# A change to a kernel

A Trainium2 kernel in Tile for eight cores. Each change is traced through the code before it is run; then its result is given, and at the end why.

## The inputs

From the reference program:

~~~python
D_MODEL = 1024
BATCH = 1
SEQ = 128
DEPTH = 2
DEC_BATCH = 1
DEC_SEQ = 128
PAST_LEN = 128
GRID_W = 64
N_MIXERS = 2
N_ATTN_LAYERS = (DEPTH + N_MIXERS - 1) // N_MIXERS
N_CONV_LAYERS = DEPTH // N_MIXERS
N_HEADS = 8
HEAD_DIM = 64
V_DIM = 2 * HEAD_DIM
ROPE_THETA = 10000.0
Q_BLOCK = 128
CONV_WIDTH = 31
N_EXPERTS = 16
N_GROUPS = 4
EXPERTS_PER_GROUP = N_EXPERTS // N_GROUPS
TOP_K = 2
D_EXPERT = 512
EPS = 1e-6
kernel_name = 'hybrid_diffattn_conformer_moe_prefix_dit_step'
~~~

The reference program's inputs, by name, type and shape, before any split over the cores:

~~~text
x_prompt: bfloat16 [1, 128, 1024]
x_sample: bfloat16 [1, 128, 1024]
cache_k: bfloat16 [1, 1, 128, 8, 128]
cache_v: bfloat16 [1, 1, 128, 8, 128]
c: bfloat16 [1, 1024]
c_ctx: bfloat16 [1024]
norm1_g: bfloat16 [2, 1024]
norm2_g: bfloat16 [2, 1024]
ada_w: bfloat16 [2, 1024, 6144]
ada_b: bfloat16 [2, 6144]
attn_w_qkv: bfloat16 [1, 1024, 3072]
attn_w_o: bfloat16 [1, 1024, 1024]
attn_lambda_q1: bfloat16 [1, 64]
attn_lambda_k1: bfloat16 [1, 64]
attn_lambda_q2: bfloat16 [1, 64]
attn_lambda_k2: bfloat16 [1, 64]
attn_subln_g: bfloat16 [1, 128]
conv_w_pw1: bfloat16 [1, 1024, 2048]
conv_b_pw1: bfloat16 [1, 2048]
conv_w_dw: bfloat16 [1, 31, 1024]
conv_b_dw: bfloat16 [1, 1024]
conv_ln_g: bfloat16 [1, 1024]
conv_ln_b: bfloat16 [1, 1024]
conv_w_pw2: bfloat16 [1, 1024, 1024]
conv_b_pw2: bfloat16 [1, 1024]
router_w: bfloat16 [1024, 16]
router_bias: bfloat16 [16]
moe_w_gate: bfloat16 [2, 16, 1024, 512]
moe_w_up: bfloat16 [2, 16, 1024, 512]
moe_w_down: bfloat16 [2, 16, 512, 1024]
final_norm_g: bfloat16 [1024]
~~~

## The kernel

This version passes the check below. Parts that the changes do not touch are left out, as marked.

~~~python
import math
import numpy as np
import concourse.bass as bass
import ml_dtypes
from concourse import mybir
ALL = ("core_a", "core_b", "hbm")
RG = [list(range(8))]
BF = mybir.dt.bfloat16
F32 = mybir.dt.float32
ACT = mybir.ActivationFunctionType
ALU = mybir.AluOpType
AX = mybir.AxisListType
EPS = 1e-6
def input_shard_spec():
    return {
        "x_prompt": (None, ALL, None),
        "x_sample": (None, ALL, None),
        "cache_k": (None, None, None, ALL, None),
        "cache_v": (None, None, None, ALL, None),
        "ada_w": (None, None, ALL),
        "ada_b": (None, ALL),
        "conv_w_dw": (None, None, ALL),
# ... lines 23 to 27 left out
def _rope_consts():
    t = np.arange(128)
    row, col = (t // 64).astype(np.float32), (t % 64).astype(np.float32)
# ... lines 31 to 33 left out
    C = np.zeros((128, 128), np.float32)
    S = np.zeros((128, 128), np.float32)
    R = np.zeros((128, 128), np.float32)
# ... lines 37 to 39 left out
        S[d] = sin[:, ax, f]
# ... lines 41 to 45 left out
def _bcast(ap, shape):
    return ap.broadcast_to(shape)
def kernel(tc, ins, outs):
# ... lines 49 to 56 left out
    thr_np = np.broadcast_to(np.tile(thr.reshape(1, 16), (1, 4)), (32, 64)).copy()
# ... lines 58 to 67 left out
    cf_d = nc.inline_tensor(cf_np, name="ropecs")
# ... lines 69 to 71 left out
    with es:
        W = es.enter_context(tc.sbuf_pool(name="W", bufs=1))
        P = es.enter_context(tc.sbuf_pool(name="P", bufs=1))
        PS = es.enter_context(tc.psum_pool(name="PS", bufs=2))
        def ps_misc(shape, dt, name):
            return PS.tile(shape, dt, name=name, tag="misc", bufs=2)
        def ps_gu(shape, dt, name):
            return PS.tile(shape, dt, name=name, tag="gu", bufs=3)
        ps_w = PS.tile([128, 512], F32, name="ps_w", tag="warm", bufs=1)
        def warm(n, after, w, cols=512):
            with tc.issue_after(after.ins):
                for _ in range(n):
                    nc.tensor.matmul(ps_w[:, 0:cols], lhsT=w[:, 0:128], rhs=w[:, 0:cols], start=True, stop=True)
        def ps_y(shape, dt, name):
            return PS.tile(shape, dt, name=name, tag="y", bufs=2)
        SYNC = mybir.DependencyInfo(mybir.DependencyClass.Sync, mybir.DependencyReason.DATA)
        NOSYNC = mybir.DependencyInfo(mybir.DependencyClass.NoSync, mybir.DependencyReason.DATA)
        bulk_q = []
        gates = []
        def gate(inst):
            gates.append(inst)
        def bulk(dst, src, depth=3):
            d = nc.sync.dma_start(out=dst, in_=src)
            if not bulk_q:
                for f in (first[0], first[2]):
                    tc.add_manual_dep(d.ins, f.ins.name, NOSYNC, reason="order")
            if bulk_q:
                tc.add_manual_dep(d.ins, bulk_q[-1].ins.name, NOSYNC, reason="order")
            if len(bulk_q) >= depth:
                tc.add_manual_dep(d.ins, bulk_q[-depth].ins.name, SYNC, reason="depth")
            while gates:
                tc.add_manual_dep(d.ins, gates.pop().ins.name, SYNC, reason="gate")
            bulk_q.append(d)
        nat = P.tile([128, 1024], BF, name="nat")
        nc.vector.memset(nat[64:128, :], 0.0)
        x_nat = nat[0:32, :]
        pp = P.tile([128, 4, 32], BF, name="pp")
        nc.vector.memset(pp[:], 0.0)
        cond_r = P.tile([16, 128], BF, name="cond_r")
        cb = P.tile([128, 192], BF, name="cb")
# ... lines 112 to 119 left out
        tabl = P.tile([1, 2], F32, name="tabl")
        nc.vector.memset(tabl[:], 0.0)
        cf = P.tile([128, 512], F32, name="cf")
        Ct, St, rotT = cf[:, 0:128], cf[:, 128:256], cf[:, 256:384]
        thr_t, tmc = cf[0:32, 416:480], cf[0:64, 480:512]
        tri = cb[0:32, 128:192]
        VA = P.tile([45, 128], BF, name="VA")
        VB = P.tile([66, 128], BF, name="VB")
        vrow = {}
        off = [0, 45]
        def vload(t, name, src, n, eng=nc.sync):
            V = (VA, VB)[t]
            base = (0, 45)[t]
            eng.dma_start(out=V[off[t] - base : off[t] - base + n, :], in_=src)
            vrow[name] = off[t]
            off[t] += n
        nc.scalar.activation(out=tabl[:], in_=tabl[:], func=ACT.Tanh)
        ada = [W.tile([128, 8, 768], BF, name=f"ada{l}", tag=f"ada{l}") for l in range(2)]
        adav = [ins["ada_w"][l].rearrange("(k p) n -> p k n", p=128) for l in range(2)]
        for k in range(0, 8, 2):
            bulk(ada[0][:, k : k + 2, :], adav[0][:, k : k + 2, :], depth=8)
            if k == 2:
                vload(0, "ada_b", ins["ada_b"][:, :].rearrange("l (j p) -> (l j) p", p=128), 12)
# ... lines 143 to 145 left out
        wqkv = W.tile([128, 8, 3, 128], BF, name="wqkv", tag="wqkv")
        qkvv = ins["attn_w_qkv"][0].rearrange("(k p) (c n) -> p k c n", p=128, c=3)
        def load_qkv(c):
            for h in range(2):
                bulk(wqkv[:, 4 * h : 4 * h + 4, c, :], qkvv[:, 4 * h : 4 * h + 4, c, bass.ds(pid * 128, 128)])
        load_qkv(0)
        load_qkv(1)
        ck = P.tile([128, 128], BF, name="ck")
        cv = P.tile([128, 128], BF, name="cv")
        lamr = P.tile([1, 256], BF, name="lamr")
        def load_sq(w, src, ks=range(8)):
            v = src.rearrange("(k p) n -> p k n", p=128)
            for k in ks:
                bulk(w[:, k, :], v[:, k, :])
        wg, wu, wd = {}, {}, {}
        def load_gu(l, e):
            tg = "A" if (l, e) in ((0, 0), (1, 1)) else f"{l}{e}"
            wg[l, e] = W.tile([128, 8, 512], BF, name=f"wg{l}{e}", tag="wg" + tg)
            wu[l, e] = W.tile([128, 8, 512], BF, name=f"wu{l}{e}", tag="wu" + tg)
            gv = ins["moe_w_gate"][l, e].rearrange("(k p) n -> p k n", p=128)
            uv = ins["moe_w_up"][l, e].rearrange("(k p) n -> p k n", p=128)
            for w, v in ((wg[l, e], gv), (wu[l, e], uv)):
                for k in range(0, 8, 2):
                    bulk(w[:, k : k + 2, :], v[:, k : k + 2, :])
        def load_d(l, e):
            tg = "A" if (l, e) in ((0, 0), (1, 1)) else f"{l}{e}"
            wd[l, e] = W.tile([128, 4, 1024], BF, name=f"wd{l}{e}", tag="wd" + tg)
            dv = ins["moe_w_down"][l, e].rearrange("(k p) n -> p k n", p=128)
            for k in range(4):
                bulk(wd[l, e][:, k, :], dv[:, k, :])
        ones_d = P.tile([128, 128], BF, name="ones_d")
        nc.vector.memset(ones_d[:], 1.0 / 1024.0)
        ones_f = P.tile([1, 128], F32, name="ones_f")
        nc.vector.memset(ones_f[:], 1.0)
        mhalf = P.tile([128, 2], F32, name="mhalf")
        nc.vector.memset(mhalf[:], -0.5)
        ones32 = P.tile([32, 128], BF, name="ones32")
        nc.vector.memset(ones32[:], 0.5)
        ysbB = [P.tile([128, 1024], BF, name=f"ysbB{l}") for l in range(2)]
        for l in range(2):
            nc.gpsimd.memset(ysbB[l][:], 0.0)
        upad = P.tile([128, 2, 158], BF, name="upad")
        nc.vector.memset(upad[:], 0.0)
        def allgather(dst, src, pattern, stream):
            with tc.collective(replica_groups=RG, shared_outs=[dst], sems=1, stream=stream) as cc:
                (recv,) = cc.sems
                inc = cc.remote_dma_broadcast_einops(dst, src, remote_sem=recv, repeat=pattern)
                cc.wait_inc(recv, inc, acquire=[dst])
        def alltoall(dst, src, pattern, stream):
            with tc.collective(replica_groups=RG, shared_outs=[dst], sems=1, stream=stream) as cc:
                (recv,) = cc.sems
                inc = cc.remote_dma_broadcast_einops(dst, src, remote_sem=recv, rearrange=pattern)
                cc.wait_inc(recv, inc, acquire=[dst])
        def load_small():
            nc.sync.dma_start(out=ck[:], in_=ins["cache_k"][0, 0, :, 0, :])
            nc.sync.dma_start(out=cv[:], in_=ins["cache_v"][0, 0, :, 0, :])
            for i, n in enumerate(["attn_lambda_q1", "attn_lambda_q2", "attn_lambda_k1", "attn_lambda_k2"]):
                nc.sync.dma_start(out=lamr[:, 64 * i : 64 * i + 64], in_=ins[n][:, :])
        ps_c = ps_misc([128, 16], BF, "ps_c")
        nc.tensor.transpose(ps_c[:], cond_r[:], ident[0:16, 0:16])
        condf = P.tile([128, 8, 2], F32, name="condf")
        cth = P.tile([128, 8, 2], F32, name="cth")
# ... lines 208 to 210 left out
        condT = P.tile([128, 8, 2, 2], BF, name="condT")
# ... lines 212 to 215 left out
        def modulation(l):
            ps = ps_misc([128, 6, 2, 2], F32, f"ps_mod{l}")
            for k in range(8):
                for j in range(6):
                    mod_mm = nc.tensor.matmul(
                        ps[:, j].rearrange("p c s -> p (c s)"), lhsT=ada[l][:, k, 128 * j : 128 * j + 128],
                        rhs=condT[:, k].rearrange("p c s -> p (c s)"), start=(k == 0 and j == 0), stop=(k == 7 and j == 5),
                    )
            own = P.tile([128, 6, 2], F32, name=f"mod_own{l}")
            b = VT[:, vrow["ada_b"] + 6 * l : vrow["ada_b"] + 6 * l + 6]
            nc.vector.scalar_tensor_tensor(
                out=own[:], in0=ps[:, :, 0, :], scalar=0.5, in1=b.unsqueeze(2).broadcast_to([128, 6, 2]),
                op0=ALU.mult, op1=ALU.add,
            )
            own_i = nc.vector.scalar_tensor_tensor(
                out=own[:], in0=ps[:, :, 1, :], scalar=0.5, in1=own[:], op0=ALU.mult, op1=ALU.add
            )
            if l == 0:
                warm(16, mod_mm, ada[0][:, 7, :])
                gate(own_i)
                load_qkv(2)
                load_small()
            return own
        def share_mod(l, own):
            al = P.tile([128, 8, 6, 2], F32, name=f"mod_all{l}")
            allgather(al[:].rearrange("p r j s -> p r (j s)"), own[:].rearrange("p j s -> p (j s)"), "R p f -> S p R f", f"mod{l}")
            m = al[:].rearrange("p r j s -> p (r j) s")
            res = []
            for n, (gname, c) in enumerate([("n1g", 1), ("n2g", 4)]):
                A = P.tile([128, 8, 2], F32, name=f"modA{l}_{n}")
                g = VT[:, vrow[gname] + 8 * l : vrow[gname] + 8 * l + 8]
                i = nc.vector.scalar_tensor_tensor(
                    out=A[:], in0=m[:, 8 * c : 8 * c + 8, :], scalar=1.0,
                    in1=g.unsqueeze(2).broadcast_to([128, 8, 2]), op0=ALU.add, op1=ALU.mult,
                )
                res.append(A)
            mod_i.append(i)
            mods.append(dict(
                A1=res[0][:], B1=m[:, 0:8, :], G1=m[:, 16:24, :],
                A2=res[1][:], B2=m[:, 24:32, :], G2=m[:, 40:48, :],
            ))
# ... lines 257 to 259 left out
        xT = P.tile([128, 8, 32], F32, name="xT0", tag="x", bufs=2)
        nc.vector.tensor_copy(out=xT[:], in_=ps_x[:])
        eye128 = P.tile([128, 128], F32, name="eye128")
        nc.gpsimd.tensor_copy(out=eye128[:], in_=ident)
        VT = P.tile([128, 111], F32, name="VT")
        def transpose_V(t):
            V, lo, n = ((VA, 0, 45), (VB, 45, 66))[t]
            ps_v = ps_misc([128, n], BF, f"ps_v{t}")
            nc.tensor.transpose(ps_v[:], V[:], ident[0:n, 0:n])
            nc.vector.tensor_copy(out=VT[:, lo : lo + n], in_=ps_v[:])
        eye_ms = P.tile([32, 32], F32, name="eye_ms")
        nc.vector.tensor_scalar(out=eye_ms[:], in0=ident[0:32, 0:32], scalar1=1.0 / 1024, scalar2=None, op0=ALU.mult)
        eye_f = P.tile([32, 32], F32, name="eye_f")
        nc.vector.tensor_copy(out=eye_f[:], in_=ident[0:32, 0:32])
        grams, junks = [], []
        def rstd_tok(xt, tag):
            ps = ps_misc([32, 32], F32, "ps_ss" + tag)
            for k in range(8):
                gram = nc.tensor.matmul(ps[:], lhsT=xt[:, k, :], rhs=xt[:, k, :], start=(k == 0), stop=(k == 7))
            grams.append(gram)
            junk = P.tile([32, 32], F32, name="junk" + tag, tag="junk")
            ms = P.tile([32, 1], F32, name="ms" + tag, tag="ms")
            junks.append(nc.vector.scalar_tensor_tensor(
                out=junk[:], in0=ps[:], scalar=1024.0 * EPS, in1=eye_ms[:], op0=ALU.add, op1=ALU.mult,
                accum_out=ms[:],
            ))
            rs = P.tile([32, 1], F32, name="rs" + tag, tag="rs_tok")
            nc.gpsimd.tensor_tensor(out=rs[:], in0=ms[:], in1=mhalf[0:32, 0:1], op=ALU.pow)
            return rs
        rb_mm = []
        def rstd_T(xt, tag, rs=None):
            rs = rstd_tok(xt, tag) if rs is None else rs
            ps = ps_misc([128, 32], F32, "ps_rb" + tag)
            rb_mm.append(nc.tensor.matmul(ps[:], lhsT=rs[:].broadcast_to([32, 128]), rhs=eye_f[:], start=True, stop=True))
            return ps
        def b4(ap):
            return ap.unsqueeze(3).broadcast_to([128, 8, 2, 16])
        def v4(t):
            return t[:].rearrange("p k (s i) -> p k s i", s=2)
        def modulate_T(xt, A, B, tag, rs=None):
            ps = rstd_T(xt, tag, rs)
            t = P.tile([128, 8, 32], F32, name="ht" + tag, tag="ht")
            nc.vector.tensor_tensor(out=v4(t), in0=v4(xt), in1=b4(A), op=ALU.mult)
            t2 = P.tile([128, 8, 32], F32, name="xn" + tag, tag="xn")
            nc.vector.tensor_tensor(
                out=t2[:], in0=t[:], in1=ps[:].unsqueeze(1).broadcast_to([128, 8, 32]), op=ALU.mult
            )
            hb = P.tile([128, 8, 32], BF, name="hb" + tag, tag="hb", bufs=2)
            hb_i = nc.vector.tensor_tensor(out=v4(hb), in0=v4(t2), in1=b4(B), op=ALU.add)
            return t2, hb, hb_i
        ps_r0 = rstd_T(xT, "l0a")
        xr = P.tile([128, 8, 32], F32, name="xr", tag="xn")
        nc.vector.tensor_tensor(
            out=xr[:], in0=xT[:], in1=ps_r0[:].unsqueeze(1).broadcast_to([128, 8, 32]), op=ALU.mult
        )
        transpose_V(0)
        share_mod(0, modulation(0))
        M = mods[0]
        h1f = P.tile([128, 8, 32], F32, name="h1f", tag="ht")
        h1a = P.tile([128, 8, 32], F32, name="h1a", tag="rt")
        h1o = [P.tile([128, 8, 32], BF, name=f"h1o{p}") for p in range(2)]
        h1r = W.tile([128, 2, 8, 8, 32], BF, name="h1r", tag="wd10")
# ... lines 322 to 325 left out
        for p in range(2):
            allgather(
                h1r[:, p].rearrange("p r k t -> p r (k t)"), h1o[p][:].rearrange("p k t -> p (k t)"),
                "R p f -> S p R f", f"h1{p}",
            )
        gate(lo_i)
        nc.sync.dma_start(out=cf[:], in_=cf_d[:, :])
        wo = W.tile([128, 8, 1024], BF, name="wo", tag="wo")
        load_sq(wo, ins["attn_w_o"][0])
        rw_b = P.tile([128, 8, 16], BF, name="rw_b")
        nc.sync.dma_start(out=rw_b[:], in_=ins["router_w"][:, :].rearrange("(k p) e -> p k e", p=128))
        rbias_b = P.tile([32, 16], BF, name="rbias_b")
        nc.sync.dma_start(out=rbias_b[:], in_=ins["router_bias"][:].unsqueeze(0).broadcast_to([32, 16]))
# ... lines 339 to 351 left out
        assert off == [45, 111]
        load_gu(0, 1)
        with tc.issue_after(lo_i.ins):
            lprod = P.tile([1, 2, 64], F32, name="lprod")
            nc.vector.tensor_tensor(
                out=lprod[:].rearrange("p a b -> p (a b)"), in0=lamr[:, 0:128], in1=lamr[:, 128:256], op=ALU.mult
            )
            lsum = P.tile([1, 2], F32, name="lsum")
            nc.vector.tensor_reduce(out=lsum[:], in_=lprod[:], axis=AX.X, op=ALU.add)
            lexp = P.tile([1, 2], F32, name="lexp")
            nc.scalar.activation(out=lexp[:], in_=lsum[:], func=ACT.Exp)
            nlam1 = P.tile([1, 1], F32, name="nlam1")
            lam_init = 0.8 - 0.6 * math.exp(0.0)
            nc.vector.tensor_scalar(
                out=nlam1[:], in0=lexp[:, 1:2], scalar1=lexp[:, 0:1], scalar2=lam_init, op0=ALU.subtract, op1=ALU.subtract
            )
            ps_l = ps_misc([128, 1], F32, "ps_l")
            nc.tensor.matmul(ps_l[:], lhsT=ones_f[:], rhs=nlam1[:], start=True, stop=True)
            nlam = P.tile([128, 1], F32, name="nlam")
            nc.vector.tensor_copy(out=nlam[:], in_=ps_l[:])
            ps_ck = ps_misc([128, 128], BF, "ps_ck")
            nc.tensor.transpose(ps_ck[:], ck[:], ident)
            ckT = P.tile([128, 128], F32, name="ckT")
            nc.vector.tensor_copy(out=ckT[:], in_=ps_ck[:])
        ps_qk = [ps_gu([128, 8, 2, 16], F32, f"ps_qk{c}") for c in range(2)]
        ps_vt = ps_gu([128, 8, 2, 16], F32, "ps_vt")
        for part in range(2):
            for k in range(8):
                for c in range(2):
                    nc.tensor.matmul(
                        ps_qk[c][:].rearrange("p r s i -> p r (s i)"), lhsT=wqkv[:, k, c, :], rhs=h1r[:, part, :, k, :],
                        start=(part == 0 and k == 0), stop=(part == 1 and k == 7),
                    )
        qk = P.tile([128, 2, 2, 128], F32, name="qk")
        for c in range(2):
            for s, eng in ((1, nc.vector.tensor_copy), (0, nc.scalar.copy)):
                eng(
                    out=qk[:, c, s, :].rearrange("p (r i) -> p r i", r=8),
                    in_=ps_qk[c][:].rearrange("p r s i -> p s r i")[:, s],
                )
        ps_rot = ps_misc([128, 2, 128], F32, "ps_rot")
        for c in range(2):
            rot_i = nc.tensor.matmul(ps_rot[:, c, :], lhsT=rotT, rhs=qk[:, c, 1, :], start=True, stop=True)
        kv_nat = P.tile([128, 2, 128], BF, name="kv_nat")
        v_lat = P.tile([128, 128], BF, name="v_lat")
        with tc.issue_after(rot_i.ins):
            for k in range(8):
                nc.tensor.matmul(
                    ps_vt[:].rearrange("p r s i -> p r (s i)"), lhsT=wqkv[:, k, 2, :], rhs=h1r[:, 0, :, k, :],
                    start=(k == 0), stop=(k == 7),
                )
        vt = P.tile([128, 2, 8, 16], BF, name="vt")
        nc.scalar.copy(out=vt[:], in_=ps_vt[:].rearrange("p r s i -> p s r i"))
# ... lines 405 to 407 left out
        nc.scalar.copy(out=kv_nat[:, 1, :], in_=ps_vn[:, 0, :])
        nc.scalar.copy(out=v_lat[:], in_=ps_vn[:, 1, :])
        rc = P.tile([128, 2, 128], F32, name="rc", tag="ht")
# ... lines 411 to 413 left out
        rs = P.tile([128, 2, 128], F32, name="rs", tag="rt")
# ... lines 415 to 417 left out
        qkr = P.tile([128, 2, 128], F32, name="qkr", tag="xn")
        nc.vector.tensor_tensor(out=qkr[:], in0=rc[:], in1=rs[:], op=ALU.add)
        def softmax(s, maps, n):
            mx = P.tile([128, 2], F32, name=f"mx{s}")
            nmx = P.tile([128, 2], F32, name=f"nmx{s}")
            sm = P.tile([128, 2], F32, name=f"sm{s}")
            rr = P.tile([128, 2], F32, name=f"rr{s}")
            ee = P.tile([128, 2, n, 128], BF, name=f"ee{s}")
            for m in range(2):
                nc.vector.tensor_reduce(out=mx[:, m : m + 1], in_=maps[m], axis=AX.XY, op=ALU.max)
                nc.vector.tensor_scalar(
                    out=nmx[:, m : m + 1], in0=mx[:, m : m + 1], scalar1=-0.125, scalar2=None, op0=ALU.mult
                )
                nc.scalar.activation(
                    out=ee[:, m], in_=maps[m], func=ACT.Exp, bias=nmx[:, m : m + 1], scale=0.125,
                    accum_out=sm[:, m : m + 1],
                )
            aa = P.tile([128, n, 128], BF, name=f"aa{s}")
            a0 = P.tile([128, n, 128], F32, name=f"a0{s}")
            nc.vector.reciprocal(out=rr[:, 0:1], in_=sm[:, 0:1])
            nc.vector.tensor_scalar(out=a0[:], in0=ee[:, 0], scalar1=rr[:, 0:1], scalar2=None, op0=ALU.mult)
            nc.vector.reciprocal(out=rr[:, 1:2], in_=sm[:, 1:2])
            nc.vector.tensor_scalar(out=rr[:, 1:2], in0=rr[:, 1:2], scalar1=nlam[:], scalar2=None, op0=ALU.mult)
            nc.vector.scalar_tensor_tensor(
                out=aa[:], in0=ee[:, 1], scalar=rr[:, 1:2], in1=a0[:], op0=ALU.mult, op1=ALU.add
            )
            ps_a = (ps_gu if s else ps_misc)([128, n, 128], BF, f"ps_a{s}")
            for b in range(n):
                nc.tensor.transpose(ps_a[:, b, :], aa[:, b, :], ident)
            aT = P.tile([128, n, 128], BF, name=f"aT{s}")
            nc.vector.tensor_copy(out=aT[:], in_=ps_a[:])
            return aT
        oT = P.tile([128, 8, 2, 16], BF, name="oT")
        def head_out(s, aT, vs):
            ps_o = (ps_gu if s else ps_misc)([128, 128], F32, f"ps_o{s}")
            for b, v in enumerate(vs):
                nc.tensor.matmul(ps_o[:], lhsT=aT[:, b, :], rhs=v, start=(b == 0), stop=(b == len(vs) - 1))
            osq = P.tile([128, 128], F32, name=f"osq{s}", tag="rt")
            orr = P.tile([128, 1], F32, name=f"orr{s}")
            sq = nc.scalar.activation(out=osq[:], in_=ps_o[:], func=ACT.Square, accum_out=orr[:])
            nc.vector.tensor_scalar(out=orr[:], in0=orr[:], scalar1=1.0 / 128, scalar2=EPS, op0=ALU.mult, op1=ALU.add)
            nc.gpsimd.tensor_tensor(out=orr[:], in0=orr[:], in1=mhalf[:, 0:1], op=ALU.pow)
            on = P.tile([128, 128], BF, name=f"on{s}")
            nc.vector.tensor_scalar(out=on[:], in0=ps_o[:], scalar1=orr[:], scalar2=None, op0=ALU.mult)
            ps_ot = (ps_gu if s else ps_misc)([128, 128], BF, f"ps_ot{s}")
            nc.tensor.transpose(ps_ot[:], on[:], ident)
            i = nc.vector.tensor_scalar(
                out=oT[:, :, s, :], in0=ps_ot[:].rearrange("p (r i) -> p r i", r=8),
                scalar1=VT[:, vrow["subln"] : vrow["subln"] + 1], scalar2=1.0 - lam_init, op0=ALU.mult, op1=ALU.mult,
            )
            return sq, i
        maps = [slice(64 * m, 64 * m + 64) for m in range(2)]
        ps_sc = [ps_misc([128, 1, 128], F32, f"ps_sc{m}") for m in range(2)]
        for m, sl in enumerate(maps):
            nc.tensor.matmul(ps_sc[m][:, 0, :], lhsT=qk[sl, 0, 0, :], rhs=qk[sl, 1, 0, :], start=True, stop=True)
        ps_sl = [ps_y([128, 2, 128], F32, f"ps_sl{m}") for m in range(2)]
        for m, sl in enumerate(maps):
            nc.tensor.matmul(ps_sl[m][:, 0, :], lhsT=qkr[sl, 0, :], rhs=ckT[sl, :], start=True, stop=True)
            nc.tensor.matmul(ps_sl[m][:, 1, :], lhsT=qkr[sl, 0, :], rhs=qkr[sl, 1, :], start=True, stop=True)
        aT1 = softmax(1, [ps_sl[m][:] for m in range(2)], 2)
        aT0 = softmax(0, [ps_sc[m][:] for m in range(2)], 1)
        sq_i, oT_i = head_out(1, aT1, [cv[:], v_lat[:]])
        head_out(0, aT0, [kv_nat[:, 1, :]])
        with tc.issue_after(sq_i.ins):
            rw = P.tile([128, 8, 4, 2, 4], F32, name="rw")
            rbias = P.tile([32, 4, 2, 4], F32, name="rbias")
# ... lines 484 to 486 left out
        orec = P.tile([128, 8, 32], BF, name="orec")
# ... lines 488 to 492 left out
        def proj_T(w, act, tag):
            ps = ps_misc([128, 8, 32], F32, "ps_pr" + tag)
            for dt in range(8):
                for k in range(8):
                    mm = nc.tensor.matmul(
                        ps[:, dt, :], lhsT=w[:, k, 128 * dt : 128 * dt + 128], rhs=act[:, k, :],
                        start=(k == 0), stop=(k == 7),
                    )
            proj_mm.append(mm)
            return ps
        def residual(xt, ps_mix, G, tag):
            t = P.tile([128, 8, 32], F32, name="rt" + tag, tag="rt")
            nc.vector.tensor_tensor(out=v4(t), in0=ps_mix, in1=b4(G), op=ALU.mult)
            x2 = P.tile([128, 8, 32], F32, name="x" + tag, tag="x", bufs=2)
            nc.vector.tensor_tensor(out=x2[:], in0=xt[:], in1=t[:], op=ALU.add)
            return x2
        shift_r = {}
        bds = {}
        def prep_rows(l):
            ps_b = ps_misc([64, 8, 128], BF, f"ps_b{l}")
            for k in range(8):
                nc.tensor.transpose(ps_b[:, k, :], bds[l][:, k].rearrange("p d t -> p (d t)"), ident)
            nc.scalar.copy(out=nat[32:64, :], in_=ps_b[32:64].rearrange("p k n -> p (k n)"))
        def prep_router(l):
            bx = P.tile([128, 8, 32], F32, name=f"bx{l}", tag="rt")
# ... lines 518 to 523 left out
            shift_r[l] = P.tile([32, 32], F32, name=f"shift_r{l}")
            nc.vector.tensor_copy(out=shift_r[l][:], in_=ps[:])
            bd = P.tile([128, 8, 2, 32], BF, name=f"bd{l}", tag="gsb")
# ... lines 527 to 535 left out
        xT = residual(xT, ps_mix[:].rearrange("p k (s i) -> p k s i", s=2), M["G1"], "l0b")
        def send_kv():
            ps_kn = ps_misc([128, 128], F32, "ps_kn")
            nc.tensor.transpose(ps_kn[:], qk[:, 1, 0, :], eye128[:])
            nc.scalar.copy(out=kv_nat[:, 0, :], in_=ps_kn[:])
            kvall = W.tile([128, 8, 256], BF, name="kvall", tag="wqkv")
            allgather(kvall[:], kv_nat[:].rearrange("p c n -> p (c n)"), "R p f -> S p R f", "kv")
            nc.sync.dma_start(out=outs[2][0, 0], in_=kvall[:, :, 0:128])
            nc.sync.dma_start(out=outs[3][0, 0], in_=kvall[:, :, 128:256])
        def moe(l, xT, M, during):
            T = f"m{l}"
            rs = rstd_tok(xT, T)
            t = P.tile([128, 8, 32], F32, name="ht" + T, tag="ht")
# ... lines 549 to 554 left out
            sc = P.tile([32, 4, 8], F32, name="sc" + T, tag="r_sc")
# ... lines 556 to 560 left out
            hb = P.tile([128, 8, 32], BF, name="hb" + T, tag="hb", bufs=2)
# ... lines 562 to 573 left out
            sel = P.tile([32, 4, 8], F32, name="sel" + T, tag="r_sel")
# ... lines 575 to 578 left out
            pr = P.tile([32, 4, 2, 4], F32, name="pr" + T, tag="r_pr")
# ... lines 580 to 583 left out
            gsc = P.tile([32, 4], F32, name="gsc" + T, tag="r_gsc")
            nc.vector.tensor_reduce(out=gsc[:], in_=pr[:].rearrange("p g d e -> p g (d e)"), axis=AX.X, op=ALU.max)
            gd = P.tile([32, 4, 4], F32, name="gd" + T, tag="r_gd")
# ... lines 587 to 594 left out
            off_g = P.tile([32, 4], BF, name="offg" + T, tag="r_off")
# ... lines 596 to 602 left out
            hs = [P.tile([128, 8, 8, 16], BF, name=f"hs{p}{T}", tag=f"hs{p}") for p in range(2)]
# ... lines 604 to 612 left out
            def gather_out(p):
                last = []
                for q in range(2):
                    src = ps_h[q][:, :, :, 16 * p : 16 * p + 16].rearrange("p k g c -> p g k c")
                    for d in range(2):
                        dst = hs[p][:].rearrange("p (g d) k c -> p d g k c", d=2)[:, d, :, 4 * q : 4 * q + 4, :]
                        if q == 0:
                            last.append(nc.vector.tensor_copy(out=dst, in_=src))
                        else:
                            last.append(nc.scalar.copy(out=dst, in_=src))
                return last
            hrec = [P.tile([128, 8, 8, 16], BF, name=f"hrec{p}{T}", tag=f"hrec{p}") for p in range(2)]
            def send_h(p):
                alltoall(
                    hrec[p][:].rearrange("p r k c -> p r (k c)"), hs[p][:].rearrange("p s k c -> p s (k c)"),
                    "R p S f -> S p R f", f"h{p}{T}",
                )
# ... lines 630 to 636 left out
            df = P.tile([32, 16, 4], F32, name="df" + T, tag="r_df")
# ... lines 638 to 643 left out
            rank = P.tile([32, 16], F32, name="rank" + T, tag="r_rank")
            nc.vector.tensor_reduce(out=rank[:], in_=df[:], axis=AX.X, op=ALU.add)
            gt = P.tile([32, 4, 4], F32, name="gt" + T, tag="r_gt")
# ... lines 647 to 650 left out
            den = P.tile([32, 4], F32, name="den" + T, tag="r_den")
            nc.vector.tensor_reduce(out=den[:], in_=gt[:], axis=AX.X, op=ALU.add)
            nc.vector.reciprocal(out=den[:], in_=den[:])
            gn = P.tile([32, 4, 4], F32, name="gn" + T, tag="r_gn")
# ... lines 655 to 657 left out
            dg = P.tile([32, 4, 4, 32], BF, name="dg" + T, tag="dg")
# ... lines 659 to 667 left out
            gsb = P.tile([128, 8, 64], BF, name="gsb", tag="gsb")
            with tc.issue_after(hs_i[3].ins):
                nc.scalar.copy(out=gsb[:].rearrange("p r f -> p (r f)"), in_=ps_g[:])
            grec = P.tile([128, 8, 2, 32], BF, name=f"grec{l}", tag=f"grec{l}")
# ... lines 672 to 674 left out
            pd = P.tile([32, 2, 4, 2, 16], BF, name="pd" + T, tag="r_pd")
# ... lines 676 to 682 left out
            sct = P.tile([128, 2, 32], BF, name="sct" + T, tag="sct")
            nc.vector.tensor_copy(out=sct[:], in_=ps_s[:])
            fl = P.tile([1, 1], F32, name="fl" + T, tag="fl")
# ... lines 686 to 688 left out
            fli = P.tile([1, 1], mybir.dt.int32, name="fli" + T, tag=f"fli{l}")
            nc.vector.tensor_scalar(out=fli[:], in0=fl[:], scalar1=0.0, scalar2=None, op0=ALU.is_gt)
            firsts = {}
            def experts(p, ysb):
                act = P.tile([128, 2, 4, 128], BF, name=f"act{p}{T}", tag=f"act{p}")
                for e in range(2):
                    for fp in range(2):
# ... lines 696 to 707 left out
                        for fs in ((slice(0, 1), slice(1, 2)) if e == 1 and fp == 1 else (slice(0, 2),)):
                            n = fs.stop - fs.start
                            sg = P.tile([128, 2, 128], F32, name="sg", tag="sg", bufs=2)
                            ug = P.tile([128, 2, 128], F32, name="ug", tag="ug", bufs=2)
# ... lines 712 to 727 left out
                    def mms(e, q):
                        for f in range(4):
                            firsts["dmm"] = nc.tensor.matmul(
                                py[q][:], lhsT=act[:, e, f, :], rhs=wd[l, e][:, f, 256 * q : 256 * q + 256],
                                start=(e == 0 and f == 0), stop=(e == 1 and f == 3),
                            )
# ... lines 734 to 744 left out
            yrec = [P.tile([128, 1024], BF, name=f"yrec{p}{T}", tag=f"yrec{p}") for p in range(2)]
            ysbA = P.tile([128, 1024], BF, name=f"ysbA{T}", tag="ysbA")
# ... lines 747 to 777 left out
        late = W.tile([128, 6144], BF, name="late", tag="ada0")
        diag = late[:, 0:3200].rearrange("p (w n) -> p w n", w=25)
        bp = vrow["bpw1"]
        identh = P.tile([128, 128], BF, name="identh")
        nc.gpsimd.tensor_scalar(out=identh[:], in0=ident, scalar1=0.5, scalar2=None, op0=ALU.mult)
        NPE = 25
        wdh = P.tile([128, 31], F32, name="wdh")
        def diag_pool(after):
# ... lines 786 to 788 left out
            for w in range(1, NPE, 2):
# ... lines 790 to 793 left out
                if w == 1:
                    tc.add_manual_dep(d.ins, after.ins.name, SYNC, reason="later")
                else:
                    tc.add_manual_dep(d.ins, prev.ins.name, NOSYNC, reason="order")
                prev = d
        def diag_act():
            for w in range(0, NPE, 2):
                nc.scalar.activation(
                    out=diag[:, w, :], in_=identh[:], func=ACT.Copy, scale=VT[:, vrow["wdw"] + w : vrow["wdw"] + w + 1]
                )
        wp1 = W.tile([128, 8, 2, 128], BF, name="wp1")
        wp2 = W.tile([128, 8, 1024], BF, name="wp2")
        def loads_mid(inst):
            gate(inst)
            for k in range(8):
                bulk(ada[1][:, k, :], adav[1][:, k, :])
            p1v = ins["conv_w_pw1"][0].rearrange("(k p) (c n) -> p k c n", p=128, c=2)
            for c in range(2):
                for h in range(2):
                    bulk(wp1[:, 4 * h : 4 * h + 4, c, :], p1v[:, 4 * h : 4 * h + 4, c, bass.ds(pid * 128, 128)])
        own1 = []
        def after_down(y_inst, mm_inst):
            with tc.issue_after(mm_inst.ins):
                own1.append(modulation(1))
        cba = P.tile([128, 2], F32, name="cba")
        cbh = P.tile([128, 2], F32, name="cbh")
        cbh_i = []
        def conv_bias():
            B1 = mods[1]["B1"]
            bt = P.tile([128, 8, 2, 2], BF, name="bt")
# ... lines 824 to 839 left out
        def during0(pool_inst, act_inst, mm_inst):
            diag_pool(act_inst)
            with tc.issue_after(act_inst.ins):
                diag_act()
        xT = moe(0, xT, M, (loads_mid, during0, after_down, lambda: share_mod(1, own1[0]), lambda: None))
        M = mods[1]
        tb = P.tile([128, 8, 32], BF, name="tb", tag="hb", bufs=2)
        tb_i = nc.vector.tensor_tensor(out=v4(tb), in0=v4(xT), in1=b4(M["A1"]), op=ALU.mult)
        def bv(name):
            return VT[:, vrow[name] : vrow[name] + 8].unsqueeze(2).broadcast_to([128, 8, 32])
        def v4b(name):
            return (
                VT[:, vrow[name] : vrow[name] + 8].unsqueeze(2).unsqueeze(3).broadcast_to([128, 8, 2, 16])
            )
# ... lines 854 to 861 left out
        with tc.issue_after(cb_i.ins):
            ps_rc = rstd_T(xT, "l1a", rc_tok)
        warm(2, cb_i, wo[:, 0, :], 256)
        rc_own = P.tile([128, 32], F32, name="rc_own")
        rc_i = nc.vector.tensor_copy(out=rc_own[:], in_=ps_rc[:])
        gate(rc_i)
        load_sq(wp2, ins["conv_w_pw2"][0])
        rc_all = P.tile([128, 8, 32], F32, name="rc_all", tag="xn")
        allgather(rc_all[:], rc_own[:], "R p f -> S p R f", "rc")
        ps_a = ps_gu([128, 2, 128], F32, "ps_ca")
        ps_g = ps_gu([128, 2, 128], F32, "ps_cg")
        hv = hall.rearrange("p r k (s i) -> p k s r i", s=2)
        for c, ps in ((1, ps_g), (0, ps_a)):
# ... lines 875 to 884 left out
        def r4(ap):
            return ap.rearrange("p s (r i) -> p s r i", r=8)
        th = P.tile([128, 2, 128], F32, name="th", tag="rt")
# ... lines 888 to 890 left out
        ca = P.tile([128, 2, 128], F32, name="ca", tag="ht")
# ... lines 892 to 898 left out
        acc = P.tile([128, 2, 128], F32, name="acc", tag="ht")
# ... lines 900 to 912 left out
        csb = P.tile([128, 8, 2, 16], BF, name="csb")
# ... lines 914 to 919 left out
        with tc.issue_after(csb_i.ins):
            xbias = P.tile([128, 8, 32], F32, name="xbias", tag="h", bufs=2)
            nc.vector.tensor_tensor(out=v4(xbias), in0=b4(M["G1"]), in1=v4b("bpw2"), op=ALU.mult)
            nc.vector.tensor_tensor(out=xbias[:], in0=xbias[:], in1=xT[:], op=ALU.add)
            gh = P.tile([128, 8, 2], F32, name="gh")
            nc.vector.tensor_scalar(out=gh[:], in0=M["G1"], scalar1=0.5, scalar2=None, op0=ALU.mult)
        gate(csb_i)
        load_gu(1, 0)
        load_gu(1, 1)
        load_d(1, 0)
        load_d(1, 1)
        crec = P.tile([128, 8, 32], BF, name="crec")
        alltoall(crec[:], csb[:].rearrange("p r s i -> p r (s i)"), "R p S f -> S p R f", "cv")
        ps_mu = ps_misc([128, 32], F32, "ps_mu")
        for k in range(8):
            nc.tensor.matmul(ps_mu[:], lhsT=ones_d[:], rhs=crec[:, k, :], start=(k == 0), stop=(k == 7))
        xcb = P.tile([128, 8, 32], BF, name="xcb", tag="hb", bufs=2)
# ... lines 937 to 939 left out
        xc = P.tile([128, 8, 32], F32, name="xc", tag="h", bufs=2)
# ... lines 941 to 944 left out
        xcn = P.tile([128, 8, 32], F32, name="xcn", tag="xn")
        xcg = P.tile([128, 8, 32], F32, name="xcg", tag="ht")
# ... lines 947 to 952 left out
        us = P.tile([128, 8, 32], BF, name="us")
        uth = P.tile([128, 8, 32], F32, name="uth", tag="ht")
# ... lines 955 to 957 left out
        warm(4, proj_mm[-1], wp2[:, 0, :], 256)
        xT = residual(xbias, ps_mix[:].rearrange("p k (s i) -> p k s i", s=2), gh[:], "l1b")
        xT = moe(1, xT, M, (lambda i: None, lambda a, b, c: None, lambda a, b: None, lambda: None, send_kv))
        rs_f = rstd_tok(xT, "fin")
        yb = P.tile([128, 8, 32], BF, name="yb", tag="hb", bufs=2)
        nc.vector.tensor_tensor(out=yb[:], in0=xT[:], in1=bv("fg"), op=ALU.mult)
        yn = nat[0:32, :]
        for h in range(2):
# ... lines 966 to 973 left out
        yall2 = W.tile([32, 2, 8, 512], BF, name="yall", tag="wo")
# ... lines 975 to 984 left out
~~~

## The check

Each version is built for the chip and then run in the instruction-level simulator with its race detector on. The run must end, and the outputs must be finite and agree with the reference within bounds. A version can fail by a data race, a semaphore race, a deadlock, NaN or inf, wrong values, a read of memory that it has not written, or a refusal by the build. The simulator fills memory that was never written with NaN and refuses most reads of bytes that still belong to an earlier tile. Tile gives a tile its slot at its first write; tiles of one tag take their slots in the order in which the code first writes them, while other ready work may be reordered; a deadlock over slots is found when the kernel is built. The race detector takes semaphore waits and drains, with what follows from them, as order. Queue order serves between TensorE's matmuls and transposes, except in the row-tile case below; on another engine it does not order a compute instruction's write after an earlier compute instruction's read, whatever the distance. It also counts as data races, when nothing orders them, two engines on one PSUM bank and 32-partition quadrant, reads included; two matmuls from different row tiles of one tiling mode into one bank and quadrant; and two Pool instructions in which different Q7 cores both read or both write the same 16 partitions, the cores being counted from each operand's start partition. A wait on an engine's compute instruction covers its earlier compute instructions. Most reads of SBUF or PSUM bytes last written under another tensor's name are refused, padding included.

## Change 1, to the kernel above

~~~diff
--- before.py
+++ after.py
@@ -87,10 +87,12 @@
         SYNC = mybir.DependencyInfo(mybir.DependencyClass.Sync, mybir.DependencyReason.DATA)
         NOSYNC = mybir.DependencyInfo(mybir.DependencyClass.NoSync, mybir.DependencyReason.DATA)
         bulk_q = []
+        flight = [3]
         gates = []
         def gate(inst):
             gates.append(inst)
-        def bulk(dst, src, depth=3):
+        def bulk(dst, src, depth=None):
+            depth = depth or flight[0]
             d = nc.sync.dma_start(out=dst, in_=src)
             if not bulk_q:
                 for f in (first[0], first[2]):
@@ -138,7 +140,7 @@
         adav = [ins["ada_w"][l].rearrange("(k p) n -> p k n", p=128) for l in range(2)]
         for k in range(0, 8, 2):
             bulk(ada[0][:, k : k + 2, :], adav[0][:, k : k + 2, :], depth=8)
-            if k == 2:
+            if k == 4:
                 vload(0, "ada_b", ins["ada_b"][:, :].rearrange("l (j p) -> (l j) p", p=128), 12)
                 vload(0, "n1g", ins["norm1_g"][:, :].rearrange("l (k p) -> (l k) p", p=128), 16)
                 vload(0, "n2g", ins["norm2_g"][:, :].rearrange("l (k p) -> (l k) p", p=128), 16)
@@ -149,7 +151,6 @@
             for h in range(2):
                 bulk(wqkv[:, 4 * h : 4 * h + 4, c, :], qkvv[:, 4 * h : 4 * h + 4, c, bass.ds(pid * 128, 128)])
         load_qkv(0)
-        load_qkv(1)
         ck = P.tile([128, 128], BF, name="ck")
         cv = P.tile([128, 128], BF, name="cv")
         lamr = P.tile([1, 256], BF, name="lamr")
@@ -158,15 +159,16 @@
             for k in ks:
                 bulk(w[:, k, :], v[:, k, :])
         wg, wu, wd = {}, {}, {}
-        def load_gu(l, e):
+        def load_gu(l, e, n=slice(0, 8)):
             tg = "A" if (l, e) in ((0, 0), (1, 1)) else f"{l}{e}"
-            wg[l, e] = W.tile([128, 8, 512], BF, name=f"wg{l}{e}", tag="wg" + tg)
-            wu[l, e] = W.tile([128, 8, 512], BF, name=f"wu{l}{e}", tag="wu" + tg)
+            if n.start == 0:
+                wg[l, e] = W.tile([128, 8, 512], BF, name=f"wg{l}{e}", tag="wg" + tg)
+                wu[l, e] = W.tile([128, 8, 512], BF, name=f"wu{l}{e}", tag="wu" + tg)
             gv = ins["moe_w_gate"][l, e].rearrange("(k p) n -> p k n", p=128)
             uv = ins["moe_w_up"][l, e].rearrange("(k p) n -> p k n", p=128)
-            for w, v in ((wg[l, e], gv), (wu[l, e], uv)):
-                for k in range(0, 8, 2):
-                    bulk(w[:, k : k + 2, :], v[:, k : k + 2, :])
+            chunks = [(w, v, k) for w, v in ((wg[l, e], gv), (wu[l, e], uv)) for k in range(0, 8, 2)]
+            for w, v, k in chunks[n]:
+                bulk(w[:, k : k + 2, :], v[:, k : k + 2, :])
         def load_d(l, e):
             tg = "A" if (l, e) in ((0, 0), (1, 1)) else f"{l}{e}"
             wd[l, e] = W.tile([128, 4, 1024], BF, name=f"wd{l}{e}", tag="wd" + tg)
@@ -197,10 +199,12 @@
                 inc = cc.remote_dma_broadcast_einops(dst, src, remote_sem=recv, rearrange=pattern)
                 cc.wait_inc(recv, inc, acquire=[dst])
         def load_small():
-            nc.sync.dma_start(out=ck[:], in_=ins["cache_k"][0, 0, :, 0, :])
-            nc.sync.dma_start(out=cv[:], in_=ins["cache_v"][0, 0, :, 0, :])
+            bulk(ck[:], ins["cache_k"][0, 0, :, 0, :], depth=6)
+            bulk(cv[:], ins["cache_v"][0, 0, :, 0, :], depth=6)
+            bulk(cf[:], cf_d[:, :], depth=6)
             for i, n in enumerate(["attn_lambda_q1", "attn_lambda_q2", "attn_lambda_k1", "attn_lambda_k2"]):
-                nc.sync.dma_start(out=lamr[:, 64 * i : 64 * i + 64], in_=ins[n][:, :])
+                d = nc.sync.dma_start(out=lamr[:, 64 * i : 64 * i + 64], in_=ins[n][:, :])
+                tc.add_manual_dep(d.ins, bulk_q[-1].ins.name, NOSYNC, reason="order")
         ps_c = ps_misc([128, 16], BF, "ps_c")
         nc.tensor.transpose(ps_c[:], cond_r[:], ident[0:16, 0:16])
         condf = P.tile([128, 8, 2], F32, name="condf")
@@ -213,7 +217,7 @@
         nc.vector.tensor_tensor(out=condT[:, :, 1, :], in0=condf[:], in1=condT[:, :, 0, :], op=ALU.subtract)
         mods = []
         mod_i = []
-        def modulation(l):
+        def modulation(l, then=lambda: None):
             ps = ps_misc([128, 6, 2, 2], F32, f"ps_mod{l}")
             for k in range(8):
                 for j in range(6):
@@ -221,6 +225,7 @@
                         ps[:, j].rearrange("p c s -> p (c s)"), lhsT=ada[l][:, k, 128 * j : 128 * j + 128],
                         rhs=condT[:, k].rearrange("p c s -> p (c s)"), start=(k == 0 and j == 0), stop=(k == 7 and j == 5),
                     )
+            then()
             own = P.tile([128, 6, 2], F32, name=f"mod_own{l}")
             b = VT[:, vrow["ada_b"] + 6 * l : vrow["ada_b"] + 6 * l + 6]
             nc.vector.scalar_tensor_tensor(
@@ -233,8 +238,7 @@
             if l == 0:
                 warm(16, mod_mm, ada[0][:, 7, :])
                 gate(own_i)
-                load_qkv(2)
-                load_small()
+                load_qkv(1)
             return own
         def share_mod(l, own):
             al = P.tile([128, 8, 6, 2], F32, name=f"mod_all{l}")
@@ -307,13 +311,14 @@
             hb = P.tile([128, 8, 32], BF, name="hb" + tag, tag="hb", bufs=2)
             hb_i = nc.vector.tensor_tensor(out=v4(hb), in0=v4(t2), in1=b4(B), op=ALU.add)
             return t2, hb, hb_i
-        ps_r0 = rstd_T(xT, "l0a")
+        rs0 = rstd_tok(xT, "l0a")
+        own0 = modulation(0, lambda: transpose_V(0))
+        ps_r0 = rstd_T(xT, "l0a", rs0)
         xr = P.tile([128, 8, 32], F32, name="xr", tag="xn")
         nc.vector.tensor_tensor(
             out=xr[:], in0=xT[:], in1=ps_r0[:].unsqueeze(1).broadcast_to([128, 8, 32]), op=ALU.mult
         )
-        transpose_V(0)
-        share_mod(0, modulation(0))
+        share_mod(0, own0)
         M = mods[0]
         h1f = P.tile([128, 8, 32], F32, name="h1f", tag="ht")
         h1a = P.tile([128, 8, 32], F32, name="h1a", tag="rt")
@@ -329,7 +334,8 @@
                 "R p f -> S p R f", f"h1{p}",
             )
         gate(lo_i)
-        nc.sync.dma_start(out=cf[:], in_=cf_d[:, :])
+        load_small()
+        load_qkv(2)
         wo = W.tile([128, 8, 1024], BF, name="wo", tag="wo")
         load_sq(wo, ins["attn_w_o"][0])
         rw_b = P.tile([128, 8, 16], BF, name="rw_b")
@@ -351,6 +357,15 @@
         vload(1, "bpw2", ins["conv_b_pw2"][0].rearrange("(k p) -> k p", p=128), 8)
         assert off == [45, 111]
         load_gu(0, 1)
+        ps_qk = [ps_gu([128, 8, 2, 16], F32, f"ps_qk{c}") for c in range(2)]
+        ps_vt = ps_gu([128, 8, 2, 16], F32, "ps_vt")
+        for part in range(2):
+            for k in range(8):
+                for c in range(2):
+                    qk_mm = nc.tensor.matmul(
+                        ps_qk[c][:].rearrange("p r s i -> p r (s i)"), lhsT=wqkv[:, k, c, :], rhs=h1r[:, part, :, k, :],
+                        start=(part == 0 and k == 0), stop=(part == 1 and k == 7),
+                    )
         with tc.issue_after(lo_i.ins):
             lprod = P.tile([1, 2, 64], F32, name="lprod")
             nc.vector.tensor_tensor(
@@ -365,6 +380,17 @@
             nc.vector.tensor_scalar(
                 out=nlam1[:], in0=lexp[:, 1:2], scalar1=lexp[:, 0:1], scalar2=lam_init, op0=ALU.subtract, op1=ALU.subtract
             )
+        qk = P.tile([128, 2, 2, 128], F32, name="qk")
+        for c in range(2):
+            for s, eng in ((1, nc.vector.tensor_copy), (0, nc.scalar.copy)):
+                eng(
+                    out=qk[:, c, s, :].rearrange("p (r i) -> p r i", r=8),
+                    in_=ps_qk[c][:].rearrange("p r s i -> p s r i")[:, s],
+                )
+        ps_rot = ps_misc([128, 2, 128], F32, "ps_rot")
+        for c in range(2):
+            rot_i = nc.tensor.matmul(ps_rot[:, c, :], lhsT=rotT, rhs=qk[:, c, 1, :], start=True, stop=True)
+        with tc.issue_after(rot_i.ins):
             ps_l = ps_misc([128, 1], F32, "ps_l")
             nc.tensor.matmul(ps_l[:], lhsT=ones_f[:], rhs=nlam1[:], start=True, stop=True)
             nlam = P.tile([128, 1], F32, name="nlam")
@@ -373,28 +399,14 @@
             nc.tensor.transpose(ps_ck[:], ck[:], ident)
             ckT = P.tile([128, 128], F32, name="ckT")
             nc.vector.tensor_copy(out=ckT[:], in_=ps_ck[:])
-        ps_qk = [ps_gu([128, 8, 2, 16], F32, f"ps_qk{c}") for c in range(2)]
-        ps_vt = ps_gu([128, 8, 2, 16], F32, "ps_vt")
-        for part in range(2):
-            for k in range(8):
-                for c in range(2):
-                    nc.tensor.matmul(
-                        ps_qk[c][:].rearrange("p r s i -> p r (s i)"), lhsT=wqkv[:, k, c, :], rhs=h1r[:, part, :, k, :],
-                        start=(part == 0 and k == 0), stop=(part == 1 and k == 7),
-                    )
-        qk = P.tile([128, 2, 2, 128], F32, name="qk")
-        for c in range(2):
-            for s, eng in ((1, nc.vector.tensor_copy), (0, nc.scalar.copy)):
-                eng(
-                    out=qk[:, c, s, :].rearrange("p (r i) -> p r i", r=8),
-                    in_=ps_qk[c][:].rearrange("p r s i -> p s r i")[:, s],
-                )
-        ps_rot = ps_misc([128, 2, 128], F32, "ps_rot")
-        for c in range(2):
-            rot_i = nc.tensor.matmul(ps_rot[:, c, :], lhsT=rotT, rhs=qk[:, c, 1, :], start=True, stop=True)
+        maps = [slice(64 * m, 64 * m + 64) for m in range(2)]
+        ps_sc = ps_misc([128, 2, 128], F32, "ps_sc")
+        with tc.issue_after(rot_i.ins):
+            for m, sl in enumerate(maps):
+                sc_i = nc.tensor.matmul(ps_sc[:, m, :], lhsT=qk[sl, 0, 0, :], rhs=qk[sl, 1, 0, :], start=True, stop=True)
         kv_nat = P.tile([128, 2, 128], BF, name="kv_nat")
         v_lat = P.tile([128, 128], BF, name="v_lat")
-        with tc.issue_after(rot_i.ins):
+        with tc.issue_after(sc_i.ins):
             for k in range(8):
                 nc.tensor.matmul(
                     ps_vt[:].rearrange("p r s i -> p r (s i)"), lhsT=wqkv[:, k, 2, :], rhs=h1r[:, 0, :, k, :],
@@ -466,18 +478,14 @@
                 scalar1=VT[:, vrow["subln"] : vrow["subln"] + 1], scalar2=1.0 - lam_init, op0=ALU.mult, op1=ALU.mult,
             )
             return sq, i
-        maps = [slice(64 * m, 64 * m + 64) for m in range(2)]
-        ps_sc = [ps_misc([128, 1, 128], F32, f"ps_sc{m}") for m in range(2)]
-        for m, sl in enumerate(maps):
-            nc.tensor.matmul(ps_sc[m][:, 0, :], lhsT=qk[sl, 0, 0, :], rhs=qk[sl, 1, 0, :], start=True, stop=True)
         ps_sl = [ps_y([128, 2, 128], F32, f"ps_sl{m}") for m in range(2)]
         for m, sl in enumerate(maps):
             nc.tensor.matmul(ps_sl[m][:, 0, :], lhsT=qkr[sl, 0, :], rhs=ckT[sl, :], start=True, stop=True)
             nc.tensor.matmul(ps_sl[m][:, 1, :], lhsT=qkr[sl, 0, :], rhs=qkr[sl, 1, :], start=True, stop=True)
+        aT0 = softmax(0, [ps_sc[:, m : m + 1, :] for m in range(2)], 1)
         aT1 = softmax(1, [ps_sl[m][:] for m in range(2)], 2)
-        aT0 = softmax(0, [ps_sc[m][:] for m in range(2)], 1)
+        head_out(0, aT0, [kv_nat[:, 1, :]])
         sq_i, oT_i = head_out(1, aT1, [cv[:], v_lat[:]])
-        head_out(0, aT0, [kv_nat[:, 1, :]])
         with tc.issue_after(sq_i.ins):
             rw = P.tile([128, 8, 4, 2, 4], F32, name="rw")
             rbias = P.tile([32, 4, 2, 4], F32, name="rbias")
@@ -865,7 +873,9 @@
         rc_own = P.tile([128, 32], F32, name="rc_own")
         rc_i = nc.vector.tensor_copy(out=rc_own[:], in_=ps_rc[:])
         gate(rc_i)
+        flight[0] = 4
         load_sq(wp2, ins["conv_w_pw2"][0])
+        load_gu(1, 0, slice(0, 2))
         rc_all = P.tile([128, 8, 32], F32, name="rc_all", tag="xn")
         allgather(rc_all[:], rc_own[:], "R p f -> S p R f", "rc")
         ps_a = ps_gu([128, 2, 128], F32, "ps_ca")
@@ -924,10 +934,9 @@
             gh = P.tile([128, 8, 2], F32, name="gh")
             nc.vector.tensor_scalar(out=gh[:], in0=M["G1"], scalar1=0.5, scalar2=None, op0=ALU.mult)
         gate(csb_i)
-        load_gu(1, 0)
+        load_gu(1, 0, slice(2, 8))
         load_gu(1, 1)
         load_d(1, 0)
-        load_d(1, 1)
         crec = P.tile([128, 8, 32], BF, name="crec")
         alltoall(crec[:], csb[:].rearrange("p r s i -> p r (s i)"), "R p S f -> S p R f", "cv")
         ps_mu = ps_misc([128, 32], F32, "ps_mu")
@@ -957,7 +966,10 @@
         ps_mix = proj_T(wp2, us, "p2")
         warm(4, proj_mm[-1], wp2[:, 0, :], 256)
         xT = residual(xbias, ps_mix[:].rearrange("p k (s i) -> p k s i", s=2), gh[:], "l1b")
-        xT = moe(1, xT, M, (lambda i: None, lambda a, b, c: None, lambda a, b: None, lambda: None, send_kv))
+        def loads_last(inst):
+            gate(inst)
+            load_d(1, 1)
+        xT = moe(1, xT, M, (loads_last, lambda a, b, c: None, lambda a, b: None, lambda: None, send_kv))
         rs_f = rstd_tok(xT, "fin")
         yb = P.tile([128, 8, 32], BF, name="yb", tag="hb", bufs=2)
         nc.vector.tensor_tensor(out=yb[:], in0=xT[:], in1=bv("fg"), op=ALU.mult)
~~~

### Trace

1. The hunks in order.
- `flight = [3]`, `depth = depth or flight[0]`: default depth of `bulk`.
- `k == 4`: position of the VA loads on the sync queue.
- `load_qkv(1)` moves into `modulation(0)`; `load_qkv(2)` and `load_small()` move after `gate(lo_i)`.
- `load_gu` takes a slice of its 8 chunks.
- `load_small` sends ck, cv and cf through `bulk`; the lamr loads get an order edge.
- `modulation` gains `then`; the misc order becomes ps_ss, ps_mod0, ps_v0, ps_rb.
- The q/k matmuls move ahead of the lambda work; ps_l and ps_ck go behind `rot_i`.
- `ps_sc` changes from two misc tiles [128,1,128] to one [128,2,128], written after `rot_i`; ps_vt goes behind `sc_i`.
- Softmax and head_out run s=0 before s=1.
- `flight[0] = 4`; two chunks of wg10 load early; `load_d(1, 1)` moves into `loads_last`.

2. Does `bulk` still work at the edges? `flight` is set before `bulk` is called. With depth 3, the first `load_qkv(0)` call sees len(bulk_q)=4 and waits on `bulk_q[-3]`, the k=2 chunk. With depth=6 in `load_small`, `bulk_q` holds 4+2+2=8 plus anything hidden, so `bulk_q[-6]` exists. Every edge points backward, so there is no cycle among them.

3. Are the VA rows still written before `transpose_V(0)` reads all 45? `range(0, 8, 2)` yields 0, 2, 4, 6, so `k == 4` fires once. The loads are traced before the transpose, so the read-after-write dependency stands. `vrow["ada_b"]` is set before `modulation` looks it up.

4. Can the new misc order lock up at two slots? ps_ss takes one slot and ps_mod0 the other. ps_v0 needs ps_ss released, which the junk op `scalar_tensor_tensor` on `in0=ps[:]` does, depending on nothing later. Then `own` reads VT columns from the ps_v0 copy, and ps_mod0 frees at `own_i`. ps_rb takes whichever slot is free. `then()` runs before `own` in code, so VT's writer is traced first. No cycle arises. `modulation(1)` gets the no-op default.

5. Who writes the moved inputs before their first reads? `load_qkv(1)` runs within `modulation(0)`, before the q/k matmuls read `wqkv[:, k, 1, :]`. `load_qkv(2)` is traced before ps_vt reads `wqkv[:, k, 2, :]`. cf is written in `load_small`, and `rotT` is first read by the ps_rot matmul afterwards. ck, cv and lamr are written in the same call, ahead of the transposes and `lprod`. The gates `own_i` and `lo_i` rest on earlier loads only: VA, ada[0] and the mod allgather. Those sync DMAs come before the gated ones, so the sync queue does not wait on itself.

6. Misc order in attention: ps_rot, ps_l, ps_ck, ps_sc. ps_rot is released by the hidden reader at lines 415 to 417, or ps_l by the `nlam` copy, and ps_ck by the `ckT` copy. None of these needs ps_sc. The `issue_after` edges run rot_i to ps_l/ps_ck/ps_sc and sc_i to ps_vt, all forward. The tag of the tile ps_vn is in the left-out lines 405 to 407; in either tag its first write follows ps_vt and so follows ps_sc. Then ps_a0, ps_o0 and ps_ot0 follow after ps_sc has been read by the two Exp activations. No lock shows.

7. What do the two ps_sc matmuls write? `ps_sc = ps_misc([128, 2, 128], F32, "ps_sc")` is 2·128·4 = 1024 bytes per partition, and PSUM tiles are padded to one bank, so both halves lie in one 2 KiB bank. The loop:
 - m=0: `sl` = 0:64, `lhsT=qk[0:64, 0, 0, :]`, `rhs=qk[0:64, 1, 0, :]`, output `ps_sc[:, 0, :]`, bytes 0 to 511, partitions 0 to 127.
 - m=1: `sl` = 64:128, `lhsT=qk[64:128, ...]`, output `ps_sc[:, 1, :]`, bytes 512 to 1023, partitions 0 to 127.

8. Are these from different row tiles? K is 64 in both. The Trainium skill's TensorE page takes the row of the tile position from the operands' start partition, so m=0 sits at row 0 and m=1 at row 64, both 64 rows by 128 columns: one tiling mode, two row tiles. Outputs cover all four quadrants of one bank. The PSUM page of the Trainium skill says that different row tiles cannot access one bank at the same time, that software must order them, and that two such writes into one bank and quadrant raise a collision. Disjoint columns do not help, since the bank and quadrant are what count.

9. Does anything order the pair? Both are TensorE instructions under `tc.issue_after(rot_i.ins)`, which adds only NoSync edges from `rot_i` to each, none between them. Tile gives two TensorE instructions queue order only, and the check excepts row tiles from that order. The ckT work and ps_vt matmuls add no wait that separates m=0's completion from m=1; ps_vt is ordered after `sc_i`, the later one. Even if the scheduler places ps_l or ps_ck between them, no line forces a wait on the m=0 matmul. The old code held the two maps in `ps_sc[m]`, separate misc tiles and so separate banks; `ps_sl[m]` still does so, with both matmuls of each tile on one row tile. The suspicion stands: a PSUM bank conflict.

10. Remaining reads of ps_sc: `ps_sc[:, m : m + 1, :]` gives [128,1,128], matching `ee[:, m]` with n=1, and `axis=AX.XY` fits. In the s=0 then s=1 order, `osq` (tag rt) and `oT` slices stay disjoint or released in code order. `sq_i` and `oT_i` are still bound from head_out(1).

11. `load_gu(1, 0, slice(0, 2))` makes both tiles since start is 0, and writes chunks k=0 and 2 of wg; `slice(2, 8)` finds the dictionary entries and writes the other six. The eight chunks are covered. `load_d(1, 1)` uses tag "wdA" after wd00; the position of the first callback inside `moe` is left out, and so is `down`, so its order against the first wd[1,1] read is not judged.

12. Weighing. Slot cycles, missing writers and gates close on printed lines. The ps_sc pair is a certain structural fault: two row tiles, one bank, all quadrants, no semaphore between. It is expected that the build goes through and that the race detector reports the two score matmuls in the first attention layer, before any value comparison.

Verdict before the run: it fails with a data race (chance of passing: 5 in 100).

### Result

The version failed with a data race.

~~~text
concourse.bass_interp.WorkerRaceCondition: Worker process crashed during simulation: 1 (exit code 1), 2 (exit code 1), 3 (exit code 1), 4 (exit code 1), 5 (exit code 1), 6 (exit code 1), 7 (exit code 1), 8 (exit code 1)
Worker 1 raised bass_rust.PsumBankConflict: PSUM bank conflict (core 0): PE WRITE(ps_sc_408) and the earlier PE WRITE(ps_sc_408) both use PSUM bank 1, partitions 0-31, and nothing orders them: the earlier instruction is PE instruction #227 and engine PE is only synchronized with PE instructions through #224. PSUM collision: two Tensor Engine matmuls from different row tiles (stationary operands at SBUF partitions 0 and 64, tiling mode 64x128) write the same PSUM bank quadrant (partitions 0-127 and 0-127) without ordering. The PE array runs different row tiles of one tiling mode concurrently; o [cut]
Prior Instruction I-409 :  PE Matmult wait:S[Activation_88]>=5 out=[dt.float32@ps_sc_408_set:[[256, 128], [1, 128]]] in=[dt.float32@qk_392_set+256:[[512, 64], [1, 128]], dt.float32@qk_392_set:[[512, 64], [1, 128]]] start_tensor_calc=True stop_tensor_calc=True tile_size=(64, 128) tile_position=(0, 0)  layer=timed_kernel
Current Instruction I-410 :  PE Matmult out=[dt.float32@ps_sc_408_set+128:[[256, 128], [1, 128]]] in=[dt.float32@qk_392_set+33024:[[512, 64], [1, 128]], dt.float32@qk_392_set+32768:[[512, 64], [1, 128]]] start_tensor_calc=True stop_tensor_calc=True tile_size=(64, 128) tile_position=(64, 0)  update:S[PE_88]+=2 layer=timed_kernel
Prior Instruction Traceback:
File "kernel.py", line 406, in kernel
sc_i = nc.tensor.matmul(ps_sc[:, m, :], lhsT=qk[sl, 0, 0, :], rhs=qk[sl, 1, 0, :], start=True, stop=True)
~~~

## Trying a fix

Steps 7 to 9 found this fault: I-409 at `tile_position=(0, 0)` and I-410 at `(64, 0)` both write `ps_sc_408`, bank 1, and PE is synchronized only through #224, not #227. Each map needs its own bank; tag gu avoids holding both misc slots.

~~~diff
--- before.py
+++ after.py
@@ -401,8 +401,8 @@
             nc.vector.tensor_copy(out=ckT[:], in_=ps_ck[:])
         maps = [slice(64 * m, 64 * m + 64) for m in range(2)]
-        ps_sc = ps_misc([128, 2, 128], F32, "ps_sc")
+        ps_sc = [ps_gu([128, 1, 128], F32, f"ps_sc{m}") for m in range(2)]
         with tc.issue_after(rot_i.ins):
             for m, sl in enumerate(maps):
-                sc_i = nc.tensor.matmul(ps_sc[:, m, :], lhsT=qk[sl, 0, 0, :], rhs=qk[sl, 1, 0, :], start=True, stop=True)
+                sc_i = nc.tensor.matmul(ps_sc[m][:, 0, :], lhsT=qk[sl, 0, 0, :], rhs=qk[sl, 1, 0, :], start=True, stop=True)
         kv_nat = P.tile([128, 2, 128], BF, name="kv_nat")
         v_lat = P.tile([128, 128], BF, name="v_lat")
@@ -483,5 +483,5 @@
             nc.tensor.matmul(ps_sl[m][:, 0, :], lhsT=qkr[sl, 0, :], rhs=ckT[sl, :], start=True, stop=True)
             nc.tensor.matmul(ps_sl[m][:, 1, :], lhsT=qkr[sl, 0, :], rhs=qkr[sl, 1, :], start=True, stop=True)
-        aT0 = softmax(0, [ps_sc[:, m : m + 1, :] for m in range(2)], 1)
+        aT0 = softmax(0, [ps_sc[m][:] for m in range(2)], 1)
         aT1 = softmax(1, [ps_sl[m][:] for m in range(2)], 2)
         head_out(0, aT0, [kv_nat[:, 1, :]])
~~~

Two live tiles never share a bank, so the row tiles separate. The banks stay at 2+3+1+2 = 8. The gu order becomes ps_qk0, ps_qk1, ps_sc0, ps_sc1, ps_vt; the last two need only the ps_qk slots, freed by the copies into `qk`. No slot cycle shows. The remaining risk is a second fault in left-out lines, chiefly where `loads_last` is called inside `moe`, or another user of tag wg10. Chance of passing: 82 in 100.

The patched version passed the check.

The run confirms that separate gu tiles satisfy the check with the new load and softmax order kept; the patched version was not run on a chip. The patch cures the fault and leaves the two score matmuls unordered in separate banks. It gives up some room in gu: `ps_sc1` and `ps_vt` now reuse the slots of the `ps_qk` tiles. `ps_sl` already had a tile per map. No run tested the other hunks alone.

## Why change 1 failed

The deciding rule stands in the check and in the Trainium skill's PSUM page: different row tiles of one tiling mode may not write one bank and quadrant unordered. Before the change two misc tiles, `ps_sc{m}`, protected the pair.

The chip is exposed to the same fault: that page measured error 1004 for such pairs at 4 or more fp32 columns per matmul, and these write 128. This kernel on a chip: not run.

The trace in hindsight. The trace's forecast was right, and steps 7 to 9 decided it. Recounted: `bulk_q` holds 4+2+2 = 8 at `load_small`, the score tile is 1024 bytes, the chunk slices make 2 + 6 = 8. Step 5's list of what `own_i` rests on is too short, since the modulation matmuls also read `condT`. Step 12 is false where it says that slot cycles, missing writers and gates "close on printed lines": `lo_i` is set on a left-out line, the readers of ps_rot are left out, and step 11 left the order of `load_d(1, 1)` unjudged. Steps 2, 5, 6 and 11 touched left-out lines (hidden bulk loads, the readers of ps_rot, the tile ps_vn, the callback's place in `moe`) and said so, except step 5. Step 3 also rests on a left-out line without saying so: the printed loads fill 12 + 16 + 16 = 44 rows of `VA`, and the load of the 45th is not printed. The patched version keeps the new load order, the softmax order and the early gate chunks, so it settles those doubts for the check. It takes the score tiles out of misc, so step 6's misc order with ps_sc in it was not tested by that pass; but change 1 itself was built and reached the simulator, and a deadlock over slots would have been found at its build.

To carry over. When matmul outputs are merged into one PSUM tile, compare the start partitions of their operands: matmuls from different row tiles of one tiling mode whose outputs meet in one bank and quadrant need separate banks, or a wait or an explicit drain between them, since TensorE queue order does not serve there.
